# A change to a kernel

A Trainium2 kernel in raw Bass. Each change is traced through the code before it is run; then its result is given, and at the end why.

## The inputs

From the reference program:

~~~python
D_MODEL = 1024
BATCH = 1
SEQ = 256
DEPTH = 1
HEAD_DIM = 64
FOX_HEADS = 8
MOBA_HEADS = 8
FOX_WIDTH = FOX_HEADS * HEAD_DIM
MOBA_WIDTH = MOBA_HEADS * HEAD_DIM
MIX_WIDTH = FOX_WIDTH + MOBA_WIDTH
IN_WIDTH = 4 * FOX_WIDTH + FOX_HEADS + 4 * MOBA_WIDTH
FOX_Q_BLOCK = 128
MOBA_BLOCK = 256
MOBA_TOPK = 3
MOBA_Q_CHUNK = 16
RMS_EPS = 1e-6
kernel_name = "hybrid_fox_moba_block"
_drawn_inputs = setup_inputs
def setup_inputs(seed: int = 0) -> dict:
    key = jax.random.key(seed)
    kx, k1, k2, k3, k4, k5 = jax.random.split(key, 6)
    x = jax.random.normal(kx, (BATCH, SEQ, D_MODEL), jnp.float32)
    norm_pre_g = 1.0 + 0.02 * jax.random.normal(k1, (DEPTH, D_MODEL), jnp.float32)
    w_in = jax.random.normal(k2, (DEPTH, D_MODEL, IN_WIDTH), jnp.float32) * D_MODEL ** -0.5
    fox_forget_b = jax.random.uniform(k3, (DEPTH, FOX_HEADS), jnp.float32, minval=1.0, maxval=5.0)
    w_out = jax.random.normal(k4, (DEPTH, MIX_WIDTH, D_MODEL), jnp.float32) * MIX_WIDTH ** -0.5
    norm_post_g = 1.0 + 0.02 * jax.random.normal(k5, (DEPTH, D_MODEL), jnp.float32)
    return {"x": x, "norm_pre_g": norm_pre_g, "w_in": w_in, "fox_forget_b": fox_forget_b,
            "w_out": w_out, "norm_post_g": norm_post_g}
def setup_inputs(seed=0):
    import zlib
    import numpy as np
    out = dict(_drawn_inputs(seed))
    spreads = {}
    factors = {}
    for name, (base, spread) in spreads.items():
        noise = np.random.default_rng([zlib.crc32(name.encode()), seed]).standard_normal(out[name].shape)
        drawn = base * np.exp(spread * noise) if base else spread * noise
        out[name] = __import__('jax').numpy.asarray(drawn.astype(out[name].dtype))
    for name, factor in factors.items():
        out[name] = (out[name] * factor).astype(out[name].dtype)
    return out
~~~

## The kernel

This version passes the check below. Parts that the changes do not touch are left out, as marked.

~~~python
from contextlib import ExitStack
import concourse.bass as bass
from concourse import mybir
F32 = mybir.dt.float32
F32R = mybir.dt.float32r
ALU = mybir.AluOpType
ACT = mybir.ActivationFunctionType
AX_X = mybir.AxisListType.X
P = 128
SEQ = 256
D_MODEL = 1024
HEAD_DIM = 64
HEADS = 8
KT = D_MODEL // P
TT = SEQ // P
PAIRS = 2 * HEADS // 2
FOX_PAIRS = HEADS // 2
HALF = D_MODEL // 2
UNIT = 1024
V_UNITS, G_UNITS, QK_UNITS = 8, PAIRS, 2 * PAIRS
UNITS = V_UNITS + G_UNITS + QK_UNITS
QK_0 = V_UNITS + G_UNITS
RING = 4
OUT_OWN = 4
EPS = 1e-6
SCALE = HEAD_DIM ** -0.5
MASKED = -1e32
PARTS = ("hi", "lo")
X_LOADS = 4
WARM_UP = 9
N_CONST = 4
PASSES = ((0, 0), (0, 1), (1, 0))
NB = P + SEQ
def hybrid_layer(nc, xt, x, g_pre, w_units, w_f, f_bias, w_out, g_post, out):
    ctx = ExitStack()
    def sb(name, shape, dt=F32):
        return ctx.enter_context(nc.sbuf_tensor(name, shape, dt))
    def sem(name):
        return ctx.enter_context(nc.semaphore(name))
    with ctx:
        x_t = sb("x_t", [P, KT, SEQ])
        xg = [sb(f"xg_{n}", [P, KT, SEQ], F32R) for n in PARTS]
        h32 = sb("h32", [P, KT, SEQ])
        h = [sb(f"h_{n}", [P, KT, SEQ], F32R) for n in PARTS]
        squares = sb("squares", [P, KT, SEQ])
        gpre_col = sb("gpre_col", [P, KT])
        gpost_row = sb("gpost_row", [P, D_MODEL])
# ... lines 48 to 58 left out
        bias = sb("bias", [P, 2, NB])
        logits = sb("logits", [P, 2, NB])
        probs = sb("probs", [P, 2, NB])
        p_t0 = [sb(f"p_t0_{n}", [P, 2, SEQ], F32R) for n in PARTS]
        p_t1 = [sb(f"p_t1_{n}", [P, 2, P], F32R) for n in PARTS]
        gate = sb("gate", [P, PAIRS, SEQ])
        y32 = sb("y32", [P, SEQ])
        ident = sb("ident", [P, P])
        ones = sb("ones", [P, P])
        causal = sb("causal", [P, NB])
        dist = sb("dist", [P, NB])
        slope_col = sb("slope_col", [P, HEADS])
        diag = sb("diag", [P, TT, P])
        rrow = sb("rrow", [P, SEQ])
        ms = sb("ms", [P, TT])
        root = sb("root", [P, TT])
        rstd = sb("rstd", [P, TT])
        newton = sb("newton", [P, 2, TT])
        mx = sb("mx", [P, 4])
        neg_max = sb("neg_max", [P, 4])
        row_sum = sb("row_sum", [P, 4])
        row_inv = sb("row_inv", [P, 4])
        out_sq = sb("out_sq", [P, TT, 2])
        y = xg
        decay = squares
        x_nat = x_t[:, :, :].rearrange("p a b -> p (a b)").rearrange("p (t d) -> p t d", t=TT)
        fz = logits[0:HEADS, :, :].rearrange("p a n -> p (a n)").rearrange("p (a n) -> p a n", n=SEQ)
        ones_row = probs[0:HEADS, 0, 0:SEQ]
        f_neg = probs[0:HEADS, 1, 0:SEQ]
        scaled = [m[:, :, :].rearrange("p a n -> p (a n)")[:, 0:HALF] for m in (probs, logits)]
        junk = bias[:, :, :].rearrange("p a n -> p (a n)")[:, 0:HALF]
        decay_dram = nc.dram_tensor("decay_rows_scratch", (HEADS, SEQ), F32, kind="Internal").ap()
        bank = [ctx.enter_context(nc.psum_tensor(f"bank{b}", [P, HALF], F32)) for b in range(8)]
        v_banks = [[bank[2], bank[3]], [bank[4], bank[5]]]
        ssq_ps, rrow_ps, f_ps = bank[6], bank[1], bank[7]
        s0_ps = bank[2][:, 0:2 * P].rearrange("p (a n) -> p a n", a=2)
        s1_ps = bank[3][:, :].rearrange("p (a n) -> p a n", a=2)
        pt0_ps = bank[4][:, :].rearrange("p (a n) -> p a n", a=2)
        pt1_ps = bank[5][:, 0:2 * P].rearrange("p (a n) -> p a n", a=2)
        pv_ps = bank[6][:, :].rearrange("p (a n) -> p a n", a=2)
        out_groups = [(0, 0, bank[7]), (0, 1, bank[0]), (1, 0, bank[1]), (1, 1, bank[2])]
        def group_bank(t, c):
            return out_groups[2 * t + c][2]
        s_g_in, s_wf_in, s_fb_in = sem("g_pre_in"), sem("w_f_in"), sem("f_bias_in")
        s_x_in = [sem(f"x_in{c}") for c in range(X_LOADS)]
        s_gpost_in, s_xnat_in = sem("gpost_in"), sem("x_nat_in")
        s_raw_in = [sem(f"raw_in{s}") for s in range(RING)]
        s_raw_out_in = [sem(f"raw_out_in{s}") for s in range(2)]
        s_vpair_in = [sem(f"v_pair_in{s}") for s in range(2)]
        s_hi, s_lo = sem("unit_hi"), sem("unit_lo")
        s_used = sem("unit_used")
        s_ohi, s_olo = sem("out_unit_hi"), sem("out_unit_lo")
        s_pool, s_dve = sem("pool_chain"), sem("dve_chain")
        s_ones, s_const = sem("ones"), sem("constants")
        s_xghi, s_xglo = sem("xg_hi"), sem("xg_lo")
        s_table = sem("activation_table")
        s_wfg, s_f = sem("wfg_ready"), sem("f_ready")
        s_sq, s_sqsum, s_ssq = sem("squares_done"), sem("square_sums"), sem("ssq_ready")
        s_ms, s_root, s_rstd = sem("mean_square"), sem("root_ready"), sem("rstd_ready")
        s_diag, s_rbc, s_rrow = sem("diag_ready"), sem("rstd_broadcast"), sem("rrow_ready")
        s_fabs, s_fexp, s_fln = sem("f_abs"), sem("f_exp"), sem("f_ln")
# ... lines 120 to 122 left out
        s_gmul, s_gate = sem("gate_products"), sem("gates_ready")
        s_qhi, s_qlo = sem("q_hi"), sem("q_lo")
        s_khi, s_klo = sem("k_hi"), sem("k_lo")
        s_qk = sem("scores_ready")
        s_bias = sem("bias_ready")
        s_logits = sem("logits_ready")
        s_nmax = sem("neg_max_ready")
        s_exp = sem("exp_done")
        s_inv, s_norm = sem("row_inv_ready"), sem("probs_normed")
        s_pt = sem("probs_transposed")
        s_pthi, s_ptlo = sem("pt_hi"), sem("pt_lo")
        s_pv = sem("pv_ready")
        s_y, s_yhi, s_ylo = sem("y_ready"), sem("y_hi"), sem("y_lo")
        s_group = sem("out_group")
        s_osq, s_oms, s_oroot = sem("out_squares"), sem("out_mean_square"), sem("out_root")
        s_scaled = [sem(f"scaled{c}") for c in range(2)]
        s_fin = [sem(f"fin_ready{c}") for c in range(2)]
        s_stored = sem("stored")
        block = ctx.enter_context(nc.Block())
        @block.sync
        def _(sp):
            n = KT // X_LOADS
            sp.dma_start(gpre_col[:, :], g_pre).then_inc(s_g_in, 16)
            for c in range(X_LOADS):
                sp.dma_start(x_t[:, n * c:n * c + n, :], xt[:, n * c:n * c + n, :]).then_inc(s_x_in[c], 16)
                if c == 0:
                    sp.dma_start(wf[:, :, :], w_f).then_inc(s_wf_in, 16)
                sp.dma_start(raw[:, c, :], w_units[c]).then_inc(s_raw_in[c], 16)
            sp.dma_start(fb_col[:, :], f_bias).then_inc(s_fb_in, 16)
            def load_unit(r, s):
                sp.wait_ge(s_lo, r * RING + s + 1 - RING)
                sp.dma_start(raw[:, s, :], w_units[r * RING + s]).then_inc(s_raw_in[s], 16)
            for s in range(RING):
                load_unit(1, s)
            for u in range(V_UNITS, QK_0 + RING):
                load_unit(u // RING, u % RING)
                j = (u - V_UNITS - 3) // 2
                if u % 2 and 0 <= j < OUT_OWN:
                    if j > 1:
                        sp.wait_ge(s_olo, j - 1)
                    sp.dma_start(raw_out[:, j % 2, :], w_out[j]).then_inc(s_raw_out_in[j % 2], 16)
            sp.dma_start(gpost_row[:, :], g_post[0:1, :].to_broadcast((P, D_MODEL))).then_inc(s_gpost_in, 16)
            with sp.Fori(QK_0 // RING + 1, UNITS // RING) as r:
                for s in range(RING):
                    load_unit(r, s)
            for s in range(RING):
                sp.wait_ge(s_lo, UNITS + s + 1 - RING)
                sp.dma_start(raw[:, s, :], w_out[OUT_OWN + s]).then_inc(s_raw_in[s], 16)
            sp.wait_ge(s_h32, KT)
            sp.dma_start(x_nat, x).then_inc(s_xnat_in, 16)
            for t in range(TT):
                for c in range(2):
                    sp.wait_ge(s_fin[c], t + 1)
                    sp.dma_start(out[t, :, c * HALF:(c + 1) * HALF],
                                 x_nat[:, t, c * HALF:(c + 1) * HALF]).then_inc(s_stored, 16)
            sp.wait_ge(s_stored, 16 * len(out_groups))
        @block.gpsimd
        def _(pool):
            done = [0]
            def link(ins):
                done[0] += 1
                ins.then_inc(s_pool, 1)
                pool.wait_ge(s_pool, done[0])
            pool.memset(ones[:, :], 1.0).then_inc(s_ones, 1)
            link(pool.memset(ident[:, :], 0.0))
            pool.affine_select(out=ident[:, :], in_=ident[:, :], compare_op=ALU.not_equal, fill=1.0,
                               base=0, pattern=[[-1, P]], channel_multiplier=1).then_inc(s_const, 1)
            for n in range(2):
                pool.memset(k[n][:, :, :].bitcast(F32), 0.0).then_inc(s_const, 1)
            pool.memset(ones_row, 1.0).then_inc(s_const, 1)
            pool.memset(causal[:, :], 0.0).then_inc(s_pool, 1)
# ... lines 194 to 207 left out
            for c in range(1, X_LOADS):
                pool.wait_ge(s_sq, c + 1)
                link(pool.tensor_tensor(squares[:, 0:n, :], squares[:, 0:n, :], squares[:, n * c:n * c + n, :], ALU.add))
            pool.tensor_tensor(squares[:, 0, :], squares[:, 0, :], squares[:, 1, :], ALU.add).then_inc(s_sqsum, 1)
            def fox_bias(i):
                for lo, hi in ((0, P), (P, NB)):
                    last = pool.tensor_tensor(bias[:, :, lo:hi], decay[:, bass.ds(2 * i, 2), 0:hi - lo],
                                              causal[:, lo:hi].unsqueeze(1).to_broadcast((P, 2, hi - lo)), ALU.add)
                    if lo == 0:
                        last.then_inc(s_bias, 1)
                last.then_inc(s_bias, 1)
            def moba_bias(i):
                for lo, hi in ((0, P), (P, NB)):
                    pool.tensor_tensor(bias[:, :, lo:hi],
                                       dist[:, lo:hi].unsqueeze(1).to_broadcast((P, 2, hi - lo)),
                                       slope_col[:, bass.ds(2 * i - HEADS, 2)].unsqueeze(2).to_broadcast((P, 2, hi - lo)),
                                       ALU.mult).then_inc(s_bias, 1)
            def norm_probs(i):
                pool.wait_ge(s_inv, i + 1)
                for t, (lo, hi) in enumerate(((0, P), (P, NB))):
                    pool.tensor_tensor(probs[:, :, lo:hi], probs[:, :, lo:hi],
                                       row_inv[:, t::2].unsqueeze(2).to_broadcast((P, 2, hi - lo)),
                                       ALU.mult).then_inc(s_norm, 1)
            def y_low(i):
                pool.wait_ge(s_yhi, i + 1)
                pool.tensor_tensor(y[1][:, bass.ds(i, 1), :], y32[:, :].unsqueeze(1),
                                   y[0][:, bass.ds(i, 1), :].bitcast(F32), ALU.subtract).then_inc(s_ylo, 1)
            def out_unit_low(j):
                pool.wait_ge(s_ohi, j + 1)
                pool.tensor_tensor(wo[1][:, j, :], raw_out[:, j % 2, :], wo[0][:, j, :].bitcast(F32),
                                   ALU.subtract).then_inc(s_olo, 1)
# ... lines 239 to 245 left out
            fox_bias(1)
            norm_probs(0)
            with pool.Fori(2, FOX_PAIRS) as i:
                pool.wait_ge(s_logits, 4 * i)
                fox_bias(i)
                norm_probs(i - 1)
                y_low(i - 2)
            with pool.Fori(FOX_PAIRS, PAIRS) as i:
                pool.wait_ge(s_logits, 4 * i)
                moba_bias(i)
                norm_probs(i - 1)
                y_low(i - 2)
            norm_probs(PAIRS - 1)
            y_low(PAIRS - 2)
            y_low(PAIRS - 1)
            for t in range(TT):
                pool.wait_ge(s_xnat_in, 16)
                pool.wait_ge(s_scaled[1], t + 1)
                pool.tensor_tensor(x_nat[:, t, HALF:], x_nat[:, t, HALF:], scaled[1], ALU.add).then_inc(s_fin[1], 1)
        @block.scalar
        def _(act):
            def unit_high(s, n, used=None):
                act.wait_ge(s_raw_in[s], n)
                if used is not None:
                    act.wait_ge(s_used, used)
                nc.scalar.activation(w[0][:, s, :], raw[:, s, :], ACT.Copy).then_inc(s_hi, 1)
            def out_unit_high(j):
                act.wait_ge(s_raw_out_in[j % 2], 16 * (j // 2 + 1))
                nc.scalar.activation(wo[0][:, j, :], raw_out[:, j % 2, :], ACT.Copy).then_inc(s_ohi, 1)
            act.wait_ge(s_ones, 1)
            nc.scalar.activation(root[:, 0:1], ones[:, 0:1], ACT.Copy).then_inc(s_table, 1)
            act.wait_ge(s_g_in, 16)
            n = KT // X_LOADS
            def square(c):
                nc.scalar.activation(squares[:, n * c:n * c + n, :], x_t[:, n * c:n * c + n, :],
                                     ACT.Square).then_inc(s_sq, 1)
            for c in range(X_LOADS):
                act.wait_ge(s_x_in[c], 16)
# ... lines 284 to 293 left out
            act.wait_ge(s_ms, 1)
            act.wait_ge(s_table, 1)
            nc.scalar.activation(root[:, :], ms[:, :], ACT.Sqrt).then_inc(s_root, 1)
            def value_high(c):
                act.wait_ge(s_used, 4 * c + 4)
                act.wait_ge(s_rstd, 1)
                for t in range(TT):
                    nc.scalar.activation(v[:, t, c * HALF:(c + 1) * HALF], v_banks[c][t][:, :], ACT.Copy,
                                         scale=rstd[:, t:t + 1]).then_inc(s_vhi, 1)
            unit_high(3, 32, 4)
            value_high(0)
# ... lines 305 to 307 left out
            act.wait_ge(s_fexp, 1)
            nc.scalar.activation(fz[:, 2, :], fz[:, 1, :], ACT.Ln, bias=1.0).then_inc(s_fln, 1)
            unit_high(1, 48, 6)
            value_high(1)
            def gate_round(r):
                for s in range(RING):
                    unit_high((s + 2) % RING, 16 * (r + 1 + (s + 2) // RING), r * RING + s - 1)
                    if r == V_UNITS // RING and s == 0:
                        act.wait_ge(s_decay, 1)
                        act.dma_start(decay_dram, fz[:, 0, :]).then_inc(s_decay_st, 16)
                    if r > V_UNITS // RING and s % 2 == 0:
                        part = slice(s // 2 * KT // 2, (s // 2 + 1) * KT // 2)
                        act.wait_ge(s_h32, (s // 2 + 1) * KT // 2)
                        nc.scalar.activation(h[0][:, part, :], h32[:, part, :], ACT.Copy).then_inc(s_hhi, 1)
                    if s % 2 and r * RING + s < QK_0 - 1:
                        out_unit_high(r * 2 - V_UNITS // 2 + s // 2)
# ... lines 324 to 327 left out
            def fetch_values(i, b):
                act.dma_start(v_pair[:, b, :, :].bitcast(F32), v[:, :, bass.ds(i * P, P)].bitcast(F32)).then_inc(s_vpair_in[b], 16)
            def probs_high(i):
                act.wait_ge(s_pt, i + 1)
                nc.scalar.activation(p_t0[0][:, :, :], pt0_ps, ACT.Copy).then_inc(s_pthi, 1)
                nc.scalar.activation(p_t1[0][:, :, :], pt1_ps, ACT.Copy).then_inc(s_pthi, 1)
            def exps(i):
                for a in range(2):
                    act.wait_ge(s_nmax, 2 * i + a + 1)
                    for t, (lo, hi) in enumerate(((0, P), (P, NB))):
                        c = 2 * a + t
                        nc.scalar.activation(probs[:, a, lo:hi], logits[:, a, lo:hi], ACT.Exp,
                                             bias=neg_max[:, c:c + 1], scale=SCALE,
                                             accum_out=row_sum[:, c:c + 1]).then_inc(s_exp, 1)
            def y_high(i):
                act.wait_ge(s_y, 2 * i + 2)
                nc.scalar.activation(y[0][:, bass.ds(i, 1), :], y32[:, :].unsqueeze(1), ACT.Copy).then_inc(s_yhi, 1)
            def query_high(i, b):
                act.wait_ge(s_used, QK_0 + 1 + 2 * i)
                nc.scalar.activation(q[0][:, b, :], bank[0][:, 0:SEQ], ACT.Copy).then_inc(s_qhi, 1)
            def key_high(i):
                act.wait_ge(s_used, QK_0 + 2 + 2 * i)
                for a in range(2):
                    rows = slice(a * HEAD_DIM, (a + 1) * HEAD_DIM)
                    nc.scalar.activation(k[0][rows, a, :], bank[1][rows, 0:SEQ], ACT.Copy).then_inc(s_khi, 1)
            def gates_silu():
                act.wait_ge(s_gmul, PAIRS)
                nc.scalar.activation(gate[:, :, :], gate[:, :, :], ACT.Silu).then_inc(s_gate, 1)
            def attend(i, b, n, first=0, fresh=False):
                unit_high((2 * b + 2) % RING, n, 2 * i + QK_0 - 1)
                if first == 0 and not fresh:
                    act.wait_ge(s_pv, i - 2)
                    y_high(i - 3)
                if first != 1:
                    fetch_values(i - 1, 1 - b)
                query_high(i, b)
                unit_high((2 * b + 3) % RING, n, 2 * i + QK_0)
                if first == 0:
                    probs_high(i - 2)
                if first != 1:
                    exps(i - 1)
                key_high(i)
# ... lines 370 to 373 left out
            act.wait_ge(s_vlo, 4)
            attend(1, 1, 16 * (QK_0 // RING + 2), first=2)
            attend(2, 0, 16 * (QK_0 // RING + 2), fresh=True)
            attend(3, 1, 16 * (QK_0 // RING + 3))
            with act.Fori(2, PAIRS // 2) as it:
                for b in range(2):
                    attend(2 * it + b, b, 16 * (it + QK_0 // RING + 1 + b))
            unit_high(2, 16 * (UNITS // RING + 1), UNITS - 1)
            act.wait_ge(s_pv, PAIRS - 2)
            y_high(PAIRS - 3)
            fetch_values(PAIRS - 1, 1)
            unit_high(3, 16 * (UNITS // RING + 1), UNITS)
            probs_high(PAIRS - 2)
            exps(PAIRS - 1)
            y_high(PAIRS - 2)
            act.wait_ge(s_pv, PAIRS - 1)
            probs_high(PAIRS - 1)
            y_high(PAIRS - 1)
            nc.scalar.activation(junk[:, 0:1], rstd[:, 0:1], ACT.Sqrt).then_inc(s_osq, 1)
            act.wait_ge(s_osq, 1)
            for t in range(TT):
                for c in range(2):
                    act.wait_ge(s_group, 2 * t + c + 1)
                    nc.scalar.activation(junk, group_bank(t, c)[:, :], ACT.Square,
                                         accum_out=out_sq[:, t, c:c + 1]).then_inc(s_osq, 1)
                    act.wait_ge(s_osq, 2 * t + c + 2)
                act.wait_ge(s_oms, t + 1)
                nc.scalar.activation(root[:, t:t + 1], ms[:, t:t + 1], ACT.Sqrt).then_inc(s_oroot, 1)
        @block.vector
        def _(dve):
            done = [0]
            def link(ins):
                done[0] += 1
                ins.then_inc(s_dve, 1)
                dve.wait_ge(s_dve, done[0])
            def unit_low(s, count):
                dve.wait_ge(s_hi, count)
                nc.vector.tensor_tensor(w[1][:, s, :], raw[:, s, :], w[0][:, s, :].bitcast(F32),
                                        ALU.subtract).then_inc(s_lo, 1)
            dve.wait_ge(s_g_in, 16)
            dve.wait_ge(s_wf_in, 16)
            nc.vector.tensor_tensor(wfg[:, :, :], wf[:, :, :],
                                    gpre_col[:, :].unsqueeze(2).to_broadcast((P, KT, HEADS)), ALU.mult).then_inc(s_wfg, 1)
            for j in range(KT):
                if j and j % (KT // X_LOADS) == 0:
# ... lines 419 to 425 left out
            dve.wait_ge(s_ssq, 1)
            nc.vector.tensor_scalar(ms[:, :], ssq_ps[:, 0:TT], 1.0 / D_MODEL, EPS, ALU.mult, ALU.add).then_inc(s_ms, 1)
            dve.wait_ge(s_root, 1)
            inv, step = newton[:, 0, :], newton[:, 1, :]
# ... lines 430 to 432 left out
            link(nc.vector.tensor_scalar(step, step, -0.5, 1.5, ALU.mult, ALU.add))
            nc.vector.tensor_tensor(rstd[:, :], inv, step, ALU.mult).then_inc(s_rstd, 1)
            dve.wait_ge(s_rstd, 1)
            dve.wait_ge(s_const, N_CONST)
            for t in range(TT):
                nc.vector.tensor_scalar(diag[:, t, :], ident[:, :], rstd[:, t:t + 1], None, ALU.mult).then_inc(s_diag, 1)
            unit_low(3, 8)
            def value_low(c):
                for t in range(TT):
                    dve.wait_ge(s_vhi, 2 * c + t + 1)
                    cols = slice(c * HALF, (c + 1) * HALF)
                    nc.vector.scalar_tensor_tensor(out=v[:, TT + t, cols], in0=v_banks[c][t][:, :],
                                                   scalar=rstd[:, t:t + 1], in1=v[:, t, cols].bitcast(F32),
                                                   op0=ALU.mult, op1=ALU.subtract).then_inc(s_vlo, 1)
            dve.wait_ge(s_rbc, 1)
            nc.vector.tensor_copy(rrow[:, :], rrow_ps[:, 0:SEQ]).then_inc(s_rrow, 1)
# ... lines 449 to 460 left out
            link(nc.vector.scalar_tensor_tensor(out=fz[:, 1, :], in0=fz[:, 2, :], scalar=1.0 / SCALE, in1=f_neg,
                                                op0=ALU.mult, op1=ALU.subtract))
            nc.vector.tensor_tensor_scan(fz[:, 0, :], ones_row, fz[:, 1, :], 0.0, ALU.mult, ALU.add).then_inc(s_decay, 1)
            value_low(1)
            def gate_round(r):
                for s in range(RING):
                    unit_low((s + 2) % RING, r * RING + s + 3)
                    if r == V_UNITS // RING:
                        for j in (2 * s, 2 * s + 1):
                            nc.vector.scalar_tensor_tensor(out=h32[:, j, :], in0=x_t[:, j, :],
                                                           scalar=gpre_col[:, j:j + 1], in1=rrow[:, :],
                                                           op0=ALU.mult, op1=ALU.mult).then_inc(s_h32, 1)
                    u = r * RING + s
                    dve.wait_ge(s_used, u + 1)
                    nc.vector.tensor_tensor(gate[:, u - V_UNITS, :], bank[s % 2][:, 0:SEQ], rrow[:, :],
                                            ALU.mult).then_inc(s_gmul, 1)
                    if r > V_UNITS // RING and s % 2 == 0:
                        dve.wait_ge(s_hhi, s // 2 + 1)
# ... lines 479 to 483 left out
            def probs_low(i):
                for n, (dst, src) in enumerate(((p_t0, pt0_ps), (p_t1, pt1_ps))):
                    dve.wait_ge(s_pthi, 2 * i + n + 1)
                    nc.vector.tensor_tensor(dst[1][:, :, :], src, dst[0][:, :, :].bitcast(F32),
                                            ALU.subtract).then_inc(s_ptlo, 1)
            def scores_there(i):
                dve.wait_ge(s_qk, i + 1)
                dve.wait_ge(s_bias, 2 * i + 2)
            def row_logits(i, a):
                for t, (lo, hi, ps) in enumerate(((0, P, s0_ps), (P, NB, s1_ps))):
                    c = 2 * a + t
                    nc.vector.tensor_tensor_reduce(out=logits[:, a, lo:hi], in0=ps[:, a, :], in1=bias[:, a, lo:hi],
                                                   scale=1.0, scalar=-3.0e38, op0=ALU.add, op1=ALU.max,
                                                   accum_out=mx[:, c:c + 1]).then_inc(s_logits, 1)
                dve.wait_ge(s_logits, 4 * i + 2 * a + 2)
                nc.vector.tensor_scalar(neg_max[:, 2 * a:2 * a + 2], mx[:, 2 * a:2 * a + 2], -SCALE, None,
                                        ALU.mult).then_inc(s_nmax, 1)
            def row_inverses(i):
                dve.wait_ge(s_exp, 4 * i + 4)
                nc.vector.reciprocal(row_inv[:, :], row_sum[:, :]).then_inc(s_inv, 1)
            def query_low(i, b):
                dve.wait_ge(s_qhi, i + 1)
                nc.vector.tensor_tensor(q[1][:, b, :], bank[0][:, 0:SEQ], q[0][:, b, :].bitcast(F32),
                                        ALU.subtract).then_inc(s_qlo, 1)
            def key_low(i):
                dve.wait_ge(s_khi, 2 * i + 2)
                for a in range(2):
                    rows = slice(a * HEAD_DIM, (a + 1) * HEAD_DIM)
                    nc.vector.tensor_tensor(k[1][rows, a, :], bank[1][rows, 0:SEQ], k[0][rows, a, :].bitcast(F32),
                                            ALU.subtract).then_inc(s_klo, 1)
            def gated(i):
                dve.wait_ge(s_pv, i + 1)
                for a in range(2):
                    rows = slice(a * HEAD_DIM, (a + 1) * HEAD_DIM)
                    nc.vector.tensor_tensor(y32[rows, :].unsqueeze(1), pv_ps[rows, a:a + 1, :],
                                            gate[rows, bass.ds(i, 1), :], ALU.mult).then_inc(s_y, 1)
            def attend(i, b, first=0):
                unit_low((2 * b + 2) % RING, QK_0 + 3 + 2 * i)
                if first == 0 and not (isinstance(i, int) and i == 2):
                    dve.wait_ge(s_norm, 2 * i - 2)
                if first != 1:
                    scores_there(i - 1)
                query_low(i, b)
                if first != 1:
                    row_logits(i - 1, 0)
                    row_logits(i - 1, 1)
                if first == 0:
                    probs_low(i - 2)
                unit_low((2 * b + 3) % RING, QK_0 + 4 + 2 * i)
                if first != 1:
                    row_inverses(i - 1)
                key_low(i)
                if first == 0:
                    if not (isinstance(i, int) and i == 2):
                        dve.wait_ge(s_ylo, i - 2)
                    gated(i - 2)
# ... lines 540 to 546 left out
                    attend(2 * it + b, b)
            unit_low(2, UNITS + 3)
            scores_there(PAIRS - 1)
            row_logits(PAIRS - 1, 0)
            row_logits(PAIRS - 1, 1)
            probs_low(PAIRS - 2)
            unit_low(3, UNITS + 4)
            row_inverses(PAIRS - 1)
            dve.wait_ge(s_ylo, PAIRS - 2)
            gated(PAIRS - 2)
            probs_low(PAIRS - 1)
            dve.wait_ge(s_ylo, PAIRS - 1)
            gated(PAIRS - 1)
            dve.wait_ge(s_gpost_in, 16)
            dve.wait_ge(s_xnat_in, 16)
            for t in range(TT):
                r, a, m = newton[:, 0, t:t + 1], newton[:, 1, t:t + 1], ms[:, t:t + 1]
                dve.wait_ge(s_osq, 2 * t + 2)
                link(nc.vector.tensor_scalar(a, out_sq[:, t, 0:1], 1.0 / D_MODEL, EPS, ALU.mult, ALU.add))
                dve.wait_ge(s_osq, 2 * t + 3)
                nc.vector.scalar_tensor_tensor(out=m, in0=out_sq[:, t, 1:2], scalar=1.0 / D_MODEL, in1=a,
                                               op0=ALU.mult, op1=ALU.add).then_inc(s_oms, 1)
                dve.wait_ge(s_oms, t + 1)
                dve.wait_ge(s_oroot, t + 1)
                link(nc.vector.reciprocal(r, root[:, t:t + 1]))
                link(nc.vector.scalar_tensor_tensor(out=a, in0=r, scalar=m, in1=r, op0=ALU.mult, op1=ALU.mult))
                link(nc.vector.tensor_scalar(a, a, -0.5, 1.5, ALU.mult, ALU.add))
                nc.vector.tensor_tensor(rstd[:, t:t + 1], r, a, ALU.mult).then_inc(s_rstd, 1)
                dve.wait_ge(s_rstd, t + 2)
                for c in (1, 0):
                    cols = slice(c * HALF, (c + 1) * HALF)
                    if t:
                        dve.wait_ge(s_fin[c], 1)
                    nc.vector.scalar_tensor_tensor(out=scaled[c], in0=group_bank(t, c)[:, :],
                                                   scalar=rstd[:, t:t + 1], in1=gpost_row[:, cols],
                                                   op0=ALU.mult, op1=ALU.mult).then_inc(s_scaled[c], 1)
                dve.wait_ge(s_scaled[0], t + 1)
                nc.vector.tensor_tensor(x_nat[:, t, 0:HALF], x_nat[:, t, 0:HALF], scaled[0], ALU.add).then_inc(s_fin[0], 1)
        @block.tensor
        def _(pe):
            def products(dst, stationary, moving, count, step=None):
                n = 0
                for j in range(count):
                    for a, b in PASSES:
                        n += 1
                        last = nc.tensor.matmul(dst, stationary(a, j), moving(b, j), start=n == 1,
                                                stop=n == count * len(PASSES))
                return last
            def value_unit(u):
                c, m = divmod(u, V_UNITS // 2)
                pe.wait_ge(s_lo, u + 1)
                if u < V_UNITS // 2:
                    pe.wait_ge(s_xglo, 2 * m + 2)
                for n in range(2):
                    j = 2 * m + n
                    for a, b in PASSES:
                        for t in range(TT):
                            last = nc.tensor.matmul(v_banks[c][t][:, :], xg[a][:, j, t * P:(t + 1) * P],
                                                    w[b][:, u % RING, n * HALF:(n + 1) * HALF],
                                                    start=j == 0 and (a, b) == PASSES[0],
                                                    stop=j == KT - 1 and (a, b) == PASSES[-1])
                last.then_inc(s_used, 1)
            def forget(c):
                pe.wait_ge(s_x_in[c], 16)
                for j in range(c * KT // X_LOADS, (c + 1) * KT // X_LOADS):
                    last = nc.tensor.matmul(f_ps[0:HEADS, 0:SEQ], wfg[:, j, :], x_t[:, j, :], start=j == 0, stop=j == KT - 1)
                return last
# ... lines 614 to 627 left out
            for t in range(TT):
                last = nc.tensor.matmul(ssq_ps[:, t:t + 1], squares[:, 0, t * P:(t + 1) * P], ones[:, 0:1],
                                        start=True, stop=True)
            last.then_inc(s_ssq, 1)
            for u in range(4, 6):
                value_unit(u)
            pe.wait_ge(s_diag, TT)
            for t in range(TT):
                last = nc.tensor.matmul(rrow_ps[:, t * P:(t + 1) * P], ones[:, :], diag[:, t, :], start=True, stop=True)
            last.then_inc(s_rbc, 1)
            for u in range(6, V_UNITS):
                value_unit(u)
            def column_unit(dst, s, x_parts):
                last = products(dst[:, 0:SEQ], lambda a, j: w[a][:, s, j * P:(j + 1) * P],
                                lambda b, j: x_parts[b][:, j, :], KT)
                last.then_inc(s_used, 1)
            def gate_unit(s, u):
                pe.wait_ge(s_lo, u + 1)
                column_unit(bank[s % 2], s, xg)
# ... lines 647 to 655 left out
            def scores(i, b):
                pe.wait_ge(s_qlo, i + 1)
                pe.wait_ge(s_klo, 2 * i + 2)
                for n, (x, z) in enumerate(PASSES):
                    nc.tensor.matmul(s0_ps, q[x][:, b, 0:P], k[z][:, :, 0:P], start=n == 0, stop=n == 2)
                for n, (x, z) in enumerate(PASSES):
                    last = nc.tensor.matmul(s1_ps, q[x][:, b, P:SEQ], k[z][:, :, :], start=n == 0, stop=n == 2)
                last.then_inc(s_qk, 1)
            def transposes(i):
                pe.wait_ge(s_norm, 2 * i + 2)
                for a in range(2):
                    nc.tensor.transpose(pt0_ps[:, a, 0:P], probs[:, a, 0:P], ident[:, :])
                    nc.tensor.transpose(pt0_ps[:, a, P:SEQ], probs[:, a, P:2 * P], ident[:, :])
                    last = nc.tensor.transpose(pt1_ps[:, a, :], probs[:, a, 2 * P:3 * P], ident[:, :])
                last.then_inc(s_pt, 1)
            def values(i, b, loads):
                pe.wait_ge(s_vpair_in[b], 16 * loads)
                pe.wait_ge(s_ptlo, 2 * i + 2)
                order = [(0, PASSES[0])] + [(1, x) for x in PASSES] + [(0, x) for x in PASSES[1:]]
                for n, (t, (x, z)) in enumerate(order):
                    dst = pv_ps if t == 0 else pv_ps[:, :, P:SEQ]
                    last = nc.tensor.matmul(dst, v_pair[:, b, x * TT + t, :], (p_t0, p_t1)[t][z][:, :, :],
                                            start=n == 0, stop=n == len(order) - 1)
                last.then_inc(s_pv, 1)
            def query(i, b):
                pe.wait_ge(s_lo, QK_0 + 1 + 2 * i)
                column_unit(bank[0], 2 * b, h)
            def key(i, b):
                pe.wait_ge(s_lo, QK_0 + 2 + 2 * i)
                column_unit(bank[1], 2 * b + 1, h)
# ... lines 686 to 693 left out
            key(1, 1)
            def attend(i, b, loads, first=False):
                pe.wait_ge(s_qlo, i)
                query(i, b)
                pe.wait_ge(s_logits, 4 * i - 4)
                scores(i - 1, 1 - b)
                if not first:
                    pe.wait_ge(s_ptlo, 2 * i - 4)
                transposes(i - 2)
                key(i, b)
                if not first:
                    pe.wait_ge(s_y, 2 * i - 4)
                values(i - 2, b, loads)
            attend(2, 0, 1, first=True)
            attend(3, 1, 1)
            with pe.Fori(2, PAIRS // 2) as it:
                for b in range(2):
                    attend(2 * it + b, b, it)
            def out_part(g, pairs):
                t, c, dst = out_groups[g]
                cols = slice(c * HALF, (c + 1) * HALF)
                for p in pairs:
                    for a, b in PASSES:
                        wide = wo[b][:, p, cols] if p < OUT_OWN else w[b][:, p - OUT_OWN, cols]
                        last = nc.tensor.matmul(dst[:, :], y[a][:, p, t * P:(t + 1) * P], wide,
                                                start=p == 0 and (a, b) == PASSES[0],
                                                stop=p == PAIRS - 1 and (a, b) == PASSES[-1])
                return last
            pe.wait_ge(s_olo, OUT_OWN)
            pe.wait_ge(s_ylo, OUT_OWN)
            out_part(0, range(0, 4))
            pe.wait_ge(s_logits, 4 * PAIRS - 4)
            scores(PAIRS - 1, 1)
            pe.wait_ge(s_ptlo, 2 * PAIRS - 4)
            transposes(PAIRS - 2)
            pe.wait_ge(s_lo, UNITS + 2)
            pe.wait_ge(s_ylo, PAIRS - 2)
            out_part(0, range(4, 6))
            pe.wait_ge(s_y, 2 * PAIRS - 4)
            values(PAIRS - 2, 0, PAIRS // 2)
            out_part(1, range(0, 6))
            pe.wait_ge(s_ptlo, 2 * PAIRS - 2)
            transposes(PAIRS - 1)
            out_part(2, range(0, 4))
            pe.wait_ge(s_y, 2 * PAIRS - 2)
            values(PAIRS - 1, 1, PAIRS // 2)
            out_part(2, range(4, 6))
            pe.wait_ge(s_logits, 4 * PAIRS)
            out_part(3, range(0, 4))
            pe.wait_ge(s_lo, UNITS + 4)
            pe.wait_ge(s_ylo, PAIRS)
            out_part(0, range(6, PAIRS)).then_inc(s_group, 1)
            out_part(1, range(6, PAIRS)).then_inc(s_group, 1)
            out_part(2, range(6, PAIRS)).then_inc(s_group, 1)
            out_part(3, range(4, PAIRS)).then_inc(s_group, 1)
def kernel(**inputs):
    import numpy as np
    import concourse.bacc as bacc
    from concourse.bass_utils import run_bass_kernel_spmd
    x = np.asarray(inputs["x"])[0]
    w_in = np.asarray(inputs["w_in"])[0]
    group = HEADS * HEAD_DIM
    names = ["qa", "ka", "va", "ga", "fa", "qb", "kb", "vb", "gb"]
    widths = [group] * 4 + [HEADS] + [group] * 4
    starts = np.cumsum([0] + widths)
    cols = {n: w_in[:, s:s + width] for n, s, width in zip(names, starts, widths)}
    def tiles(m):
        return m.reshape(KT, P, m.shape[1]).transpose(1, 0, 2)
    units = [tiles(m)[:, 2 * n:2 * n + 2].reshape(P, UNIT) for m in (cols["va"], cols["vb"]) for n in range(KT // 2)]
    def pair_unit(kind, p):
        m = cols[kind + ("a" if p < FOX_PAIRS else "b")]
        c = (p % FOX_PAIRS) * P
        return tiles(m[:, c:c + P]).reshape(P, UNIT)
    units += [pair_unit("g", p) for p in range(PAIRS)]
    for p in range(PAIRS):
        units += [pair_unit("q", p), pair_unit("k", p)]
    arrays = {
        "xt": tiles(x.T),
        "x": x.reshape(TT, P, D_MODEL).transpose(1, 0, 2),
        "g_pre": np.asarray(inputs["norm_pre_g"])[0].reshape(KT, P).T,
        "w_units": np.stack(units),
        "w_f": tiles(cols["fa"]),
        "f_bias": np.asarray(inputs["fox_forget_b"])[0].reshape(HEADS, 1),
        "w_out": np.asarray(inputs["w_out"])[0].reshape(PAIRS, P, D_MODEL),
        "g_post": np.asarray(inputs["norm_post_g"])[0].reshape(1, D_MODEL),
    }
    arrays = {n: np.ascontiguousarray(a) for n, a in arrays.items()}
    nc = bacc.Bacc("TRN2", target_bir_lowering=False, num_devices=1)
    aps = {n: nc.dram_tensor("in_" + n, a.shape, mybir.dt.from_np(a.dtype), kind="ExternalInput").ap()
           for n, a in arrays.items()}
    aps["out"] = nc.dram_tensor("out_0", (TT, P, D_MODEL), F32, kind="ExternalOutput").ap()
    hybrid_layer(nc, **aps)
    result = run_bass_kernel_spmd(nc, [{"in_" + n: a for n, a in arrays.items()}], core_ids=[0])
    return result.results[0]["out_0"].reshape(1, SEQ, D_MODEL)
~~~

## The check

Each version is built for the chip and then run in the instruction-level simulator with its race detector on. The run must end, and the outputs must be finite and agree with the reference within bounds. A version can fail by a data race, a semaphore race, a deadlock, NaN or inf, wrong values, a read of memory that it has not written, or a refusal by the build. The simulator fills memory that was never written with NaN and refuses most reads of bytes that still belong to an earlier tile.

## Change 1, to the kernel above

~~~diff
--- before.py
+++ after.py
@@ -78,15 +78,15 @@
         neg_max = sb("neg_max", [P, 4])
         row_sum = sb("row_sum", [P, 4])
         row_inv = sb("row_inv", [P, 4])
-        out_sq = sb("out_sq", [P, TT, 2])
+        out_sq = sb("out_sq", [P, 5])
         y = xg
         decay = squares
         x_nat = x_t[:, :, :].rearrange("p a b -> p (a b)").rearrange("p (t d) -> p t d", t=TT)
         fz = logits[0:HEADS, :, :].rearrange("p a n -> p (a n)").rearrange("p (a n) -> p a n", n=SEQ)
         ones_row = probs[0:HEADS, 0, 0:SEQ]
         f_neg = probs[0:HEADS, 1, 0:SEQ]
-        scaled = [m[:, :, :].rearrange("p a n -> p (a n)")[:, 0:HALF] for m in (probs, logits)]
-        junk = bias[:, :, :].rearrange("p a n -> p (a n)")[:, 0:HALF]
+        junk = squares[:, :, :].rearrange("p a b -> p (a b)").rearrange("p (t d) -> p t d", t=TT)
+        y_post = h32[:, :, :].rearrange("p a b -> p (a b)").rearrange("p (t d) -> p t d", t=TT)
         decay_dram = nc.dram_tensor("decay_rows_scratch", (HEADS, SEQ), F32, kind="Internal").ap()
         bank = [ctx.enter_context(nc.psum_tensor(f"bank{b}", [P, HALF], F32)) for b in range(8)]
         v_banks = [[bank[2], bank[3]], [bank[4], bank[5]]]
@@ -96,9 +96,9 @@
         pt0_ps = bank[4][:, :].rearrange("p (a n) -> p a n", a=2)
         pt1_ps = bank[5][:, 0:2 * P].rearrange("p (a n) -> p a n", a=2)
         pv_ps = bank[6][:, :].rearrange("p (a n) -> p a n", a=2)
-        out_groups = [(0, 0, bank[7]), (0, 1, bank[0]), (1, 0, bank[1]), (1, 1, bank[2])]
-        def group_bank(t, c):
-            return out_groups[2 * t + c][2]
+        out_groups = [(0, slice(0, HALF), bank[7][:, :]), (0, slice(HALF, D_MODEL), bank[0][:, :]),
+                      (1, slice(0, HALF), bank[1][:, :]), (1, slice(HALF, HALF + SEQ), bank[2][:, 0:SEQ]),
+                      (1, slice(HALF + SEQ, D_MODEL), bank[3][:, 0:SEQ])]
         s_g_in, s_wf_in, s_fb_in = sem("g_pre_in"), sem("w_f_in"), sem("f_bias_in")
         s_x_in = [sem(f"x_in{c}") for c in range(X_LOADS)]
         s_gpost_in, s_xnat_in = sem("gpost_in"), sem("x_nat_in")
@@ -135,8 +135,8 @@
         s_y, s_yhi, s_ylo = sem("y_ready"), sem("y_hi"), sem("y_lo")
         s_group = sem("out_group")
         s_osq, s_oms, s_oroot = sem("out_squares"), sem("out_mean_square"), sem("out_root")
-        s_scaled = [sem(f"scaled{c}") for c in range(2)]
-        s_fin = [sem(f"fin_ready{c}") for c in range(2)]
+        s_ypost, s_yscaled = sem("y_post_ready"), sem("y_post_scaled")
+        s_fin = [[sem(f"fin_ready{t}{c}") for c in range(2)] for t in range(TT)]
         s_stored = sem("stored")
         block = ctx.enter_context(nc.Block())
         @block.sync
@@ -170,12 +170,11 @@
                 sp.dma_start(raw[:, s, :], w_out[OUT_OWN + s]).then_inc(s_raw_in[s], 16)
             sp.wait_ge(s_h32, KT)
             sp.dma_start(x_nat, x).then_inc(s_xnat_in, 16)
-            for t in range(TT):
-                for c in range(2):
-                    sp.wait_ge(s_fin[c], t + 1)
-                    sp.dma_start(out[t, :, c * HALF:(c + 1) * HALF],
-                                 x_nat[:, t, c * HALF:(c + 1) * HALF]).then_inc(s_stored, 16)
-            sp.wait_ge(s_stored, 16 * len(out_groups))
+            for t, c in ((0, 0), (0, 1), (1, 0)):
+                sp.wait_ge(s_fin[t][c], 1)
+                sp.dma_start(out[t, :, c * HALF:(c + 1) * HALF],
+                             x_nat[:, t, c * HALF:(c + 1) * HALF]).then_inc(s_stored, 16)
+            sp.wait_ge(s_stored, 16 * 2 * TT)
         @block.gpsimd
         def _(pool):
             done = [0]
@@ -258,10 +257,13 @@
             norm_probs(PAIRS - 1)
             y_low(PAIRS - 2)
             y_low(PAIRS - 1)
-            for t in range(TT):
-                pool.wait_ge(s_xnat_in, 16)
-                pool.wait_ge(s_scaled[1], t + 1)
-                pool.tensor_tensor(x_nat[:, t, HALF:], x_nat[:, t, HALF:], scaled[1], ALU.add).then_inc(s_fin[1], 1)
+            pool.wait_ge(s_xnat_in, 16)
+            pool.wait_ge(s_ypost, 2)
+            pool.wait_ge(s_rstd, 2)
+            pool.tensor_tensor(y_post[:, 0, HALF:], y_post[:, 0, HALF:], rstd[:, 0:1].to_broadcast((P, HALF)),
+                               ALU.mult).then_inc(s_yscaled, 1)
+            pool.wait_ge(s_yscaled, 1)
+            pool.tensor_tensor(x_nat[:, 0, HALF:], x_nat[:, 0, HALF:], y_post[:, 0, HALF:], ALU.add).then_inc(s_fin[0][1], 1)
         @block.scalar
         def _(act):
             def unit_high(s, n, used=None):
@@ -389,16 +391,16 @@
             act.wait_ge(s_pv, PAIRS - 1)
             probs_high(PAIRS - 1)
             y_high(PAIRS - 1)
-            nc.scalar.activation(junk[:, 0:1], rstd[:, 0:1], ACT.Sqrt).then_inc(s_osq, 1)
-            act.wait_ge(s_osq, 1)
-            for t in range(TT):
-                for c in range(2):
-                    act.wait_ge(s_group, 2 * t + c + 1)
-                    nc.scalar.activation(junk, group_bank(t, c)[:, :], ACT.Square,
-                                         accum_out=out_sq[:, t, c:c + 1]).then_inc(s_osq, 1)
-                    act.wait_ge(s_osq, 2 * t + c + 2)
-                act.wait_ge(s_oms, t + 1)
-                nc.scalar.activation(root[:, t:t + 1], ms[:, t:t + 1], ACT.Sqrt).then_inc(s_oroot, 1)
+            nc.scalar.activation(junk[:, 0, 0:1], rstd[:, 0:1], ACT.Sqrt).then_inc(s_table, 1)
+            act.wait_ge(s_table, 2)
+            for n, (t, cols, group) in enumerate(out_groups):
+                act.wait_ge(s_group, n + 1)
+                nc.scalar.activation(junk[:, t, cols], group, ACT.Square, accum_out=out_sq[:, n:n + 1]).then_inc(s_osq, 1)
+                if cols.stop == D_MODEL:
+                    act.wait_ge(s_oms, t + 1)
+                    nc.scalar.activation(root[:, t:t + 1], ms[:, t:t + 1], ACT.Sqrt).then_inc(s_oroot, 1)
+            act.wait_ge(s_fin[TT - 1][1], 1)
+            act.dma_start(out[TT - 1, :, HALF:], x_nat[:, TT - 1, HALF:]).then_inc(s_stored, 16)
         @block.vector
         def _(dve):
             done = [0]
@@ -559,13 +561,22 @@
             gated(PAIRS - 1)
             dve.wait_ge(s_gpost_in, 16)
             dve.wait_ge(s_xnat_in, 16)
-            for t in range(TT):
+            def times_g(n):
+                t, cols, group = out_groups[n]
+                dve.wait_ge(s_group, n + 1)
+                nc.vector.tensor_tensor(y_post[:, t, cols], group, gpost_row[:, cols], ALU.mult).then_inc(s_ypost, 1)
+            def out_rstd(t, groups):
                 r, a, m = newton[:, 0, t:t + 1], newton[:, 1, t:t + 1], ms[:, t:t + 1]
-                dve.wait_ge(s_osq, 2 * t + 2)
-                link(nc.vector.tensor_scalar(a, out_sq[:, t, 0:1], 1.0 / D_MODEL, EPS, ALU.mult, ALU.add))
-                dve.wait_ge(s_osq, 2 * t + 3)
-                nc.vector.scalar_tensor_tensor(out=m, in0=out_sq[:, t, 1:2], scalar=1.0 / D_MODEL, in1=a,
-                                               op0=ALU.mult, op1=ALU.add).then_inc(s_oms, 1)
+                for n in groups:
+                    dve.wait_ge(s_osq, n + 1)
+                    if n == groups[0]:
+                        ins = nc.vector.tensor_scalar(m, out_sq[:, n:n + 1], 1.0 / D_MODEL, EPS, ALU.mult, ALU.add)
+                    else:
+                        ins = nc.vector.scalar_tensor_tensor(out=m, in0=out_sq[:, n:n + 1], scalar=1.0 / D_MODEL,
+                                                             in1=m, op0=ALU.mult, op1=ALU.add)
+                    if n != groups[-1]:
+                        link(ins)
+                ins.then_inc(s_oms, 1)
                 dve.wait_ge(s_oms, t + 1)
                 dve.wait_ge(s_oroot, t + 1)
                 link(nc.vector.reciprocal(r, root[:, t:t + 1]))
@@ -573,15 +584,21 @@
                 link(nc.vector.tensor_scalar(a, a, -0.5, 1.5, ALU.mult, ALU.add))
                 nc.vector.tensor_tensor(rstd[:, t:t + 1], r, a, ALU.mult).then_inc(s_rstd, 1)
                 dve.wait_ge(s_rstd, t + 2)
-                for c in (1, 0):
-                    cols = slice(c * HALF, (c + 1) * HALF)
-                    if t:
-                        dve.wait_ge(s_fin[c], 1)
-                    nc.vector.scalar_tensor_tensor(out=scaled[c], in0=group_bank(t, c)[:, :],
-                                                   scalar=rstd[:, t:t + 1], in1=gpost_row[:, cols],
-                                                   op0=ALU.mult, op1=ALU.mult).then_inc(s_scaled[c], 1)
-                dve.wait_ge(s_scaled[0], t + 1)
-                nc.vector.tensor_tensor(x_nat[:, t, 0:HALF], x_nat[:, t, 0:HALF], scaled[0], ALU.add).then_inc(s_fin[0], 1)
+            def residual(t, c, groups):
+                dve.wait_ge(s_ypost, groups)
+                cols = slice(c * HALF, (c + 1) * HALF)
+                nc.vector.scalar_tensor_tensor(out=x_nat[:, t, cols], in0=y_post[:, t, cols], scalar=rstd[:, t:t + 1],
+                                               in1=x_nat[:, t, cols], op0=ALU.mult, op1=ALU.add).then_inc(s_fin[t][c], 1)
+            times_g(0)
+            times_g(1)
+            out_rstd(0, (0, 1))
+            times_g(2)
+            residual(0, 0, 1)
+            times_g(3)
+            times_g(4)
+            out_rstd(1, (2, 3, 4))
+            residual(1, 0, 3)
+            residual(1, 1, 5)
         @block.tensor
         def _(pe):
             def products(dst, stationary, moving, count, step=None):
@@ -710,12 +727,11 @@
                 for b in range(2):
                     attend(2 * it + b, b, it)
             def out_part(g, pairs):
-                t, c, dst = out_groups[g]
-                cols = slice(c * HALF, (c + 1) * HALF)
+                t, cols, dst = out_groups[g]
                 for p in pairs:
                     for a, b in PASSES:
                         wide = wo[b][:, p, cols] if p < OUT_OWN else w[b][:, p - OUT_OWN, cols]
-                        last = nc.tensor.matmul(dst[:, :], y[a][:, p, t * P:(t + 1) * P], wide,
+                        last = nc.tensor.matmul(dst, y[a][:, p, t * P:(t + 1) * P], wide,
                                                 start=p == 0 and (a, b) == PASSES[0],
                                                 stop=p == PAIRS - 1 and (a, b) == PASSES[-1])
                 return last
@@ -737,15 +753,13 @@
             out_part(2, range(0, 4))
             pe.wait_ge(s_y, 2 * PAIRS - 2)
             values(PAIRS - 1, 1, PAIRS // 2)
-            out_part(2, range(4, 6))
             pe.wait_ge(s_logits, 4 * PAIRS)
             out_part(3, range(0, 4))
+            out_part(4, range(0, 4))
             pe.wait_ge(s_lo, UNITS + 4)
             pe.wait_ge(s_ylo, PAIRS)
-            out_part(0, range(6, PAIRS)).then_inc(s_group, 1)
-            out_part(1, range(6, PAIRS)).then_inc(s_group, 1)
-            out_part(2, range(6, PAIRS)).then_inc(s_group, 1)
-            out_part(3, range(4, PAIRS)).then_inc(s_group, 1)
+            for g, first in enumerate((6, 6, 4, 4, 4)):
+                out_part(g, range(first, PAIRS)).then_inc(s_group, 1)
 def kernel(**inputs):
     import numpy as np
     import concourse.bacc as bacc
~~~

### Trace

1. The diff, in order.
- `out_sq` becomes [P, 5]. `junk` moves from `bias` to `squares` (alias `decay`), viewed as [P, 2, 1024]. `y_post` is a new view of `h32`, and `scaled` goes.
- `out_groups` holds five groups: bank7, bank0, bank1, bank2[0:256], bank3[0:256].
- `s_ypost`, `s_yscaled` and a 2x2 `s_fin` replace `s_scaled` and the two old `s_fin`.
- SP issues three stores, and its final wait is 64.
- Pool scales and adds only token tile 0, right half.
- Act bumps `s_table` for the table preload, squares five groups without its own `s_osq` waits, and issues one store.
- DVE gets `times_g`, `out_rstd` and `residual`.
- PE writes five groups. Pairs 4 and 5 of group 2 move behind the last weight and y waits.

2. Shapes. `squares` and `h32` are KT*SEQ = 8*256 = 2048 elements per partition, and both views need 2*1024 = 2048. Group widths are 512, 512, 512, 256, 256. The last three cover 0:512, 512:768, 768:1024. Each output lies within one bank, and the moving operands have matching widths. SBUF changes only in `out_sq`, by one element.

3. Does `junk` overwrite live `decay`? The last readers are `fox_bias` for pairs 1 to 3 on Pool. `scores_there` waits `s_bias` at 2*i + 2, and the later DVE chain leads to `s_y`. Act passes `y_high(7)`, which waits `s_y` 16, before writing `junk`. That chain puts the old reads first.

4. Does `y_post` overwrite live `h32`? Act reads it in the printed `h[0]` copies, whose `s_hhi` DVE waits at 1 and 2 in the last gate round. The consumer of `h32` behind that wait is partly left out (gate_round) and is not guessed at. PE uses `h`, not `h32`, for queries and keys. The printed lines show no late `h32` reader.

5. Act's tail. The initial Copy makes `s_table` 1. The Sqrt into `junk[:, 0, 0:1]` makes it 2, and `act.wait_ge(s_table, 2)` precedes the first Square over the same byte. The Square outputs are (0, 0:512), (0, 512:1024), (1, 0:512), (1, 512:768), (1, 768:1024), all disjoint, and so are the five `out_sq` columns. Removing the `s_osq` self-waits therefore leaves no overlapping writes. The Sqrt's read of `rstd[:, 0:1]` precedes `s_osq` 1, which DVE waits for before its rewrite.

6. Mean-square handshake. For t=0, n=0: `wait s_osq 1`, write `m`, link. For n=1: `wait s_osq 2`, in-place update of `m`, `s_oms` 1. Act has `cols.stop` 1024 at n=1, so it waits `s_oms` 1 and raises `s_oroot` 1. For t=1, n=2, 3, 4 wait 3, 4, 5, with links after n=2 and n=3 and `s_oms` 2 after n=4. Act's n=3 has stop 768 and does not wait; n=4 has 1024 and waits 2. No cycle is formed. `a` is now first written from `r` and `m`, after `s_oms` and the link on `r`.

7. Residuals. DVE's `s_ypost` counts are 1, 2, then 3 after group 2, then 4 and 5. `residual(0, 0, 1)` reads group 0's product. `residual(1, 0, 3)` reads group 2's, and `residual(1, 1, 5)` waits for both quarter groups. `s_rstd` is 1 from the start phase, then 2 and 3. Pool waits `s_ypost` 2 and `s_rstd` 2, so its y_post half and `rstd[:, 0:1]` exist. `s_yscaled` separates its multiply from its add. Pool's operands are all SBUF. `x_nat` has arrived by `s_xnat_in` 16 on both engines.

8. Stores. SP waits three distinct `s_fin` semaphores, and Act waits `s_fin[1][1]`. Increments are 3*16 + 16 = 64, and `sp.wait_ge(s_stored, 16 * 2 * TT)` is 64. Two queues share the semaphore, but its only wait needs all increments, so no partial count is mistaken.

9. PE banks. Group 3 reuses bank2 (`s0_ps`) and group 4 bank3 (`s1_ps`). Both start after `pe.wait_ge(s_logits, 4 * PAIRS)`, and 32 means that DVE has read all of both for pair 7. Group 2 has pairs 0:4 and then 4:8; groups 0 and 1 have 0:6 and then 6:8; groups 3 and 4 have 0:4 and then 4:8. Each starts only at p=0. `w` slots 0 to 3 are complete at `s_lo` UNITS + 4. Values and accumulation agree.

10. Who reads a finished group? Act has `act.wait_ge(s_group, n + 1)` and then Square from `group`. DVE has `dve.wait_ge(s_group, n + 1)` and then `tensor_tensor(y_post..., group, gpost_row...)`. For n=0 both read all 128 partitions of bank7 columns 0:512 once `s_group` is 1. Is there another ordering? The old code put DVE's bank read after the `s_osq` and root handshake, which followed Act's Square. In the new code `times_g(0)` comes before `out_rstd(0, ...)`, so no `s_osq` wait precedes it, and Act waits on nothing from DVE before its Square of group 0. Nothing separates the two reads.

11. Is an unordered read pair a conflict? For ordinary SBUF data it is harmless. The Trainium skill's page "PSUM — Partial Sum Buffer" says that two engines must not access one bank and quadrant together, reads against reads included, ScalarE with VectorE among them; the chip does not arbitrate, it raises `PSUM_COLLISION`, and the readers mostly get wrong data. The paired reads in the printed attention code are serialized: `query_low` waits `s_qhi`, `probs_low` waits `s_pthi`, `value_low` waits `s_vhi`.

12. Do the other groups meet it too? `times_g(1)` waits only `s_group` 2, the count that Act also uses for bank0. `times_g(2)` follows `out_rstd(0)`, but Act goes from the root of tile 0 to group 2's Square with only `s_group` 3, so bank1 can coincide too. Groups 3 and 4 are alike. The split into bank2 and bank3 keeps PE's writes away from readers but does not order the two readers.

13. Weighing. Semaphore counts, shapes, values and memory reuse hold as far as printed. The remaining fault is the unordered Act and DVE read of one PSUM bank, met first at bank7 after `s_group` 1. Both engines are released by the same increment, and Act's only possible delay is its own earlier work. Whether the simulator's detector counts a read pair is the open point; if it does not, the version should pass. The forecast is a PSUM bank conflict.

Verdict before the run: it fails with a data race (chance of passing: 42 in 100).

### Result

The version failed with a data race.

~~~text
PsumBankConflict: PSUM bank conflict (core 0): Activation READ(bank7) and the earlier DVE READ(bank7) both use PSUM bank 7, partitions 0-31, and nothing orders them: the earlier instruction is DVE instruction #228 and engine Activation is only synchronized with DVE instructions through #227.
Prior Instruction I-1070 : DVE TensorTensor wait:S[out_group]>=1 out=[dt.float32@h32_set:[[2048, 128], [1, 512]]] in=[dt.float32@bank7_set:[[512, 128], [1, 512]], dt.float32@gpost_row_set:[[1024, 128], [1, 512]]] op=AluOpType.mult  update:S[y_post_ready]++1
Current Instruction I-659 : ACT Activation wait:S[out_group]>=1 out=[dt.float32@squares_set:[[2048, 128], [1, 512]], dt.float32@out_sq_set:[[5, 128], [1, 1]]] in=[dt.float32@bank7_set:[[512, 128], [1, 512]], 0, 1, 0] func=ActivationFunctionType.Square  update:S[out_squares]++1
~~~

## Trying a fix

Step 10 found it: DVE #228, I-1070, is `times_g(0)`, and Activation I-659 is the Square, both on bank7 after out_group 1; step 12 covers the other groups. Waiting on `s_osq` in `times_g` orders every pair and leaves Act's squares independent of the products.

~~~diff
--- before.py
+++ after.py
@@ -564,5 +564,5 @@
             def times_g(n):
                 t, cols, group = out_groups[n]
-                dve.wait_ge(s_group, n + 1)
+                dve.wait_ge(s_osq, n + 1)
                 nc.vector.tensor_tensor(y_post[:, t, cols], group, gpost_row[:, cols], ALU.mult).then_inc(s_ypost, 1)
             def out_rstd(t, groups):
~~~

`s_osq` n + 1 means that Act's Square of group n has finished, and that Square itself waited for `s_group` n + 1, so the PE writes stay ordered too. Only the five Squares raise `s_osq`. Act never waits on `s_ypost`: before `s_oms` 1 it has raised `s_osq` to 2, and before `s_oms` 2 to 5, so no cycle appears. The remaining risk is a fault in the unreached tail, or one resting on left-out `h32` readers. Chance of passing: 92 in 100.

The patched version passed the check.

The run confirms that nothing else in the tail fails the check; the patched version was not run on a chip. It cures the fault. It gives up letting a product run before or beside its group's Square. "leaves Act's squares independent of the products" is false: Act waits `s_oms` 1 before Square 2, and DVE raises it after `times_g(0)` and `times_g(1)`.

## Why change 1 failed

The rule, from the Trainium skill's page "PSUM — Partial Sum Buffer", is that two engines may not access one bank and quadrant at once, two reads included. Before the change DVE read a group's bank only after `s_osq` and `s_oroot`, so Act's Squares of that tile had finished.

A chip could be harmed, as step 11 says. Whether these two reads overlap in time on a chip is not run.

The trace in hindsight. Step 10 decided it, and step 11 supplied the rule. One phrase in step 10 is too wide: "Act waits on nothing from DVE before its Square of group 0". `y_high(PAIRS - 1)` waits `s_y` 2*7 + 2 = 16, a DVE semaphore, as step 3 says itself; the true fact is that no wait covers `times_g(0)`.

Step 13's open point is settled: the checker does count a pair of reads. Step 4 rested partly on left-out gate_round lines, as it said. The conflicts that step 12 names on the other banks are not in the message; the patched version orders them by the same `s_osq` wait.

To carry over. When a change adds or moves a PSUM access on one engine, check that it is ordered against every other engine's accesses to that bank and quadrant, reads against reads included, not just against the matmul that filled it; a shared wait on the producer's semaphore orders neither reader after the other.
